# A change to a kernel

A Trainium2 kernel in Tile. Each change is traced through the code before it is run; then its result is given, and at the end why.

## The inputs

From the reference program:

~~~python
D_MODEL = 1024
BATCH = 1
SEQ = 256
DEPTH = 1
DEC_BATCH = 1
DEC_SEQ = 1024
PAST_LEN = 128
N_GROUPS = 4
D_POOL = D_MODEL
D_CONV = D_MODEL
D_FNET = D_MODEL
G_POOL = D_POOL // N_GROUPS
G_FNET = D_FNET // N_GROUPS
POOL_WINDOWS = (2, 4, 8, 16)
CONV_WIDTH = 31
CONV_PAD = CONV_WIDTH // 2
D_FF = 4 * D_MODEL
D_PLE = 256
N_BRANCH = 3
D_IN = D_POOL + 2 * D_CONV + D_FNET + N_BRANCH * D_MODEL
SPLITS = (D_POOL, D_POOL + 2 * D_CONV, D_POOL + 2 * D_CONV + D_FNET)
EPS = 1e-6
kernel_name = "hybrid_pool_conv_fourier_encoder"
_first_inputs = setup_inputs
_narrow_inputs = setup_inputs
~~~

The reference program's inputs, by name, type and shape:

~~~text
x_prompt: float32 [1, 256, 1024]
x_sample: float32 [1, 1024, 1024]
p_prompt: float32 [1, 1, 256, 256]
p_sample: float32 [1, 1, 1024, 256]
norm_mix_g: float32 [1, 1024]
w_in: float32 [1, 1024, 7168]
b_gate: float32 [1, 3072]
pool_w: float32 [1, 4, 256, 256]
pool_scale: float32 [1, 1024]
conv_w: float32 [1, 31, 1024]
conv_b: float32 [1, 1024]
conv_ln_g: float32 [1, 1024]
conv_ln_b: float32 [1, 1024]
conv_out_w: float32 [1, 1024, 1024]
fnet_w: float32 [1, 4, 256, 256]
w_o: float32 [1, 1024, 1024]
norm_ff_g: float32 [1, 1024]
w_ff1: float32 [1, 1024, 4096]
w_ff2: float32 [1, 4096, 1024]
norm_ple_g: float32 [1, 1024]
w_ple_gate: float32 [1, 1024, 1024]
w_ple_proj: float32 [1, 256, 1024]
final_norm_g: float32 [1024]
~~~

## The kernel

This version passes the check below.

~~~python
from collections import deque
import numpy as np
import concourse.bass as bass
import concourse.tile as tile
from concourse import mybir
F32 = mybir.dt.float32
F32R = mybir.dt.float32r
AF = mybir.ActivationFunctionType
ALU = mybir.AluOpType
P = 128
KT = 8
S = 1024
R = 256
T = S + R
SLOT = 1288
WIDE = 1328
GAP = 15
TAPS = 31
CW = S + GAP + R
NB = ((0, 512), (512, 512), (1024, 256))
EW, OW = 642, 638
EPS = 1e-6
V_GMIX, V_GFF, V_GPLE, V_GFIN, V_BG, V_PS, V_CB, V_LG, V_LB, V_CWT = 0, 8, 16, 24, 32, 56, 64, 72, 80, 88
NV = V_CWT + KT * TAPS
NEDGE = 4 * 40
NCONST = NV + P + 10 + 1 + NEDGE
class Weights:
    def __init__(self, nc, pool, units):
        self.nc, self.pool, self.units = nc, pool, units
        self.raw, self.split = {}, {}
        self.loaded = self.prepared = self.at = 0
    def load(self, upto):
        while self.loaded < min(upto, len(self.units)):
            i = self.loaded
            tiles = []
            for src in self.units[i][1:]:
                w = self.pool.tile([P, 1024], F32, tag="wr", bufs=2, name=f"wr{i}_{len(tiles)}")
                self.nc.sync.dma_start(out=w, in_=src)
                tiles.append(w)
            self.raw[i] = tiles
            self.loaded += 1
    def prepare(self, upto):
        nc = self.nc
        while self.prepared < min(upto, len(self.units)):
            i = self.prepared
            self.load(i + 1)
            raw = self.raw.pop(i)
            kind, eng = self.units[i][0][0], self.units[i][0][1]
            if kind != "w":
                nc.vector.tensor_tensor(
                    out=raw[0], in0=raw[0], in1=raw[1],
                    op=ALU.add if kind == "+" else ALU.subtract)
            hi = self.pool.tile([P, 1024], F32R, tag="wh", bufs=3, name=f"wh{i}")
            lo = self.pool.tile([P, 1024], F32R, tag="wl", bufs=3, name=f"wl{i}")
            if eng in "dq":
                nc.vector.tensor_copy(out=hi, in_=raw[0])
            else:
                nc.scalar.activation(out=hi, in_=raw[0], func=AF.Copy)
            (nc.gpsimd if eng in "pq" else nc.vector).tensor_tensor(
                out=lo, in0=raw[0], in1=hi[:, :].bitcast(F32), op=ALU.subtract)
            self.split[i] = (hi, lo)
            self.prepared += 1
    def next(self):
        i = self.at
        self.at += 1
        self.prepare(i + 1)
        self.prepare(i + 3)
        self.load(i + 5)
        return self.split.pop(i)
def trunk_tile(tc, nc, a):
    from contextlib import ExitStack
    with ExitStack() as ctx:
        _trunk(ctx, tc, nc, a)
def _trunk(ctx, tc, nc, a):
    cp = ctx.enter_context(tc.tile_pool(name="const", bufs=1))
    wp = ctx.enter_context(tc.tile_pool(name="wts", bufs=2))
    bp = ctx.enter_context(tc.tile_pool(name="big", bufs=1))
    dp = ctx.enter_context(tc.tile_pool(name="spill", bufs=1, space=bass.MemoryType.DRAM))
    pm = ctx.enter_context(tc.tile_pool(name="pm", bufs=2, space=bass.MemoryType.PSUM))
    pq = ctx.enter_context(tc.tile_pool(name="pq", bufs=2, space=bass.MemoryType.PSUM))
    ctx.enter_context(tc.manual_schedule(engines={mybir.EngineType.SP}))
    dve, act, pe, pool, sp = nc.vector, nc.scalar, nc.tensor, nc.gpsimd, nc.sync
    BUFS = dict(R=16, F=8, v=2, c=2, q=2, s=3)
    count = [0]
    def slot(tag, dt=F32, name="x"):
        count[0] += 1
        cols = WIDE if tag in "vc" else SLOT
        return bp.tile([P, cols], dt, tag=tag, bufs=BUFS[tag], name=f"{name}{count[0]}")
    def spill(cols, name):
        count[0] += 1
        return dp.tile([P, cols], F32, tag=f"{name}{count[0]}", name=f"d_{name}{count[0]}")
    def mm_psum():
        count[0] += 1
        return pm.tile([P, 1536], F32, tag="mm", name=f"mm{count[0]}")
    def sm_psum():
        count[0] += 1
        return pq.tile([P, 512], F32, tag="sm", name=f"sm{count[0]}")
    def f32(ap):
        return ap.bitcast(F32)
    cst = cp.tile([P, NCONST], F32, name="cst")
    o = NV
    ident = cst[:, o:o + P]
    o += P
    mhalf = cst[:, o:o + 10]
    o += 10
    ones_col = cst[:, o:o + 1]
    o += 1
    edge = cst[:, o:o + NEDGE]
    mean_col = cp.tile([P, 1], F32, name="mean_col")
    dve.memset(mean_col, 1.0 / 1024.0)
    def vec(base, i):
        return cst[:, base + i:base + i + 1]
    bg = deque()
    def pump(budget):
        while bg and budget > 0:
            try:
                budget -= next(bg[0])
            except StopIteration:
                bg.popleft()
    def drain():
        pump(1e9)
    def passes(ps, w, x, wc, xo, blocks, first, last):
        (wh, wl), (xh, xl) = w, x
        for n, (ww, xx) in enumerate(((wh, xh), (wh, xl), (wl, xh))):
            for po, xb, size in blocks:
                pe.matmul(ps[:, po:po + size], ww[:, wc:wc + P], xx[:, xo + xb:xo + xb + size],
                          start=first and n == 0, stop=last and n == 2)
    TB = tuple((b, b, n) for b, n in NB)
    def mtile(ps, w, xs, wcs, blocks=TB, xo=0, first=True, last=True):
        for j, (x, wc) in enumerate(zip(xs, wcs)):
            passes(ps, w, x, wc, xo, blocks, first and j == 0, last and j == len(xs) - 1)
    def split(src, tag, name, cols=T, lo_tag=None, eng=dve):
        hi = slot(tag, dt=F32R, name=name + "h")
        lo = slot(lo_tag or tag, dt=F32R, name=name + "l")
        act.activation(out=hi[:, :cols], in_=src[:, :cols], func=AF.Copy)
        eng.tensor_tensor(out=lo[:, :cols], in0=src[:, :cols], in1=f32(hi[:, :cols]), op=ALU.subtract)
        return hi, lo
    def token_stat(ss, dst, lo=0, hi=T):
        n0, n1 = lo // P, hi // P
        n = n1 - n0
        pc = sm_psum()
        for j in range(n):
            pe.matmul(pc[:, j:j + 1], ss[:, lo + j * P:lo + (j + 1) * P], ones_col, start=True, stop=True)
        count[0] += 1
        c = cp.tile([P, 10], F32, tag="cmp", bufs=2, name=f"cmp{count[0]}")
        r = cp.tile([P, 10], F32, tag="cmr", bufs=2, name=f"cmr{count[0]}")
        dve.tensor_scalar(out=c[:, :n], in0=pc[:, :n], scalar1=1.0 / 1024.0, scalar2=EPS,
                          op0=ALU.mult, op1=ALU.add)
        pool.tensor_tensor(out=r[:, :n], in0=c[:, :n], in1=mhalf[:, :n], op=ALU.pow)
        for j0 in range(0, n, 4):
            ps = sm_psum()
            m = min(4, n - j0)
            for j in range(m):
                pe.matmul(ps[:, j * P:(j + 1) * P], r[:, j0 + j:j0 + j + 1].to_broadcast([P, P]), ident,
                          start=True, stop=True)
            act.activation(out=dst[:, lo + j0 * P:lo + (j0 + m) * P], in_=ps[:, :m * P], func=AF.Copy)
    w_in = a["w_in"]
    units = [("wa", a["w_proj"][0]), ("wa", a["w_proj"][1])]
    units += [("wp", w_in[7 - i]) for i in range(8)]
    units += [("+a", w_in[24 + 2 * g], w_in[25 + 2 * g]) for g in range(4)]
    units += [("wa", a["w_sp"])]
    units += [("-a", w_in[24 + 2 * g], w_in[25 + 2 * g]) for g in range(4)]
    for i in range(8):
        units += [("wp", w_in[16 + i]), ("wp", w_in[8 + i])]
        units += [("wp", w_in[32 + 2 * i]), ("wp", w_in[33 + 2 * i])]
    units += [("wp", w_in[48 + i]) for i in range(8)]
    for i in range(4):
        units += [("wd", a["w_conv"][2 * i]), ("wd", a["w_conv"][2 * i + 1])]
        if i % 2 == 0:
            units.append(("wd", a["w_pool"][i // 2]))
    units += [("wa", a["w_fnet"][0]), ("wa", a["w_fnet"][1])]
    units += [("wd", a["w_o"][i]) for i in range(8)]
    for j in range(8):
        units += [("wd", a["w_ff1"][4 * j + i]) for i in range(4)]
        units += [("wd", a["w_ff2"][4 * j + i]) for i in range(4)]
    units += [("wq", a["w_gate"][i]) for i in range(8)] * 2
    W = Weights(nc, wp, units)
    K8 = [k * P for k in range(KT)]
    pt = []
    for k in range(2):
        t = slot("q", name="pT")
        sp.dma_start(out=t[:, :T], in_=a["pT"][k])
        pt.append(t)
        W.load(k + 1)
    F = []
    for k in range(KT):
        t = slot("F", name="xT")
        sp.dma_start(out=t[:, :T], in_=a["xT"][k])
        F.append(t)
    sp.dma_start(out=cst, in_=a["cst"])
    ph = [split(pt[k], "R", "p") for k in range(2)]
    ss = slot("c", name="ss")
    for k in range(KT):
        if k == 0:
            act.activation(out=ss[:, :T], in_=F[k][:, :T], func=AF.Square)
        else:
            sq = slot("v", name="sq")
            act.activation(out=sq[:, :T], in_=F[k][:, :T], func=AF.Square)
            dve.tensor_tensor(out=ss[:, :T], in0=ss[:, :T], in1=sq[:, :T], op=ALU.add)
    rb = cp.tile([P, T], F32, tag="rb", name="rb")
    proj_d = []
    for i in range(8):
        if i == 4:
            token_stat(ss, rb)
        if i % 4 == 0:
            w = W.next()
        ps = mm_psum()
        mtile(ps, w, ph, [k * 512 + (i % 4) * P for k in range(2)])
        st = slot("s", name="prj")
        act.activation(out=st[:, :T], in_=ps[:, :T], func=AF.Copy)
        d = spill(T, "proj")
        sp.dma_start(out=d, in_=st[:, :T])
        proj_d.append(d)
    X = []
    for k in range(KT):
        dve.scalar_tensor_tensor(out=F[k][:, :T], in0=F[k][:, :T], scalar=vec(V_GMIX, k), in1=rb,
                                 op0=ALU.mult, op1=ALU.mult)
        X.append(split(F[k], "R", "xn"))
    def fold(k):
        x = F[k]
        t = slot("s", name="fold")
        act.activation(out=t[:, 0:513:512], in_=x[:, 0:513:512], func=AF.Copy)
        dve.tensor_tensor(out=t[:, 1:512], in0=x[:, 1:512], in1=x[:, 1023:512:-1], op=ALU.add)
        yield .62
        dve.tensor_tensor(out=t[:, 513:1024], in0=x[:, 1:512], in1=x[:, 1023:512:-1], op=ALU.subtract)
        yield .62
        dve.tensor_tensor(out=x[:, 513:640], in0=x[:, 1025:1152], in1=x[:, 1279:1152:-1], op=ALU.add)
        dve.tensor_tensor(out=x[:, 642:769], in0=x[:, 1025:1152], in1=x[:, 1279:1152:-1], op=ALU.subtract)
        act.activation(out=x[:, 512:642:129], in_=x[:, 1024:1153:128], func=AF.Copy)
        act.activation(out=x[:, 640:641], in_=t[:, 256:257], func=AF.Copy)
        yield .4
        dve.tensor_tensor(out=x[:, 0:256], in0=t[:, 0:256], in1=t[:, 512:256:-1], op=ALU.add)
        dve.tensor_tensor(out=x[:, 256:512], in0=t[:, 0:256], in1=t[:, 512:256:-1], op=ALU.subtract)
        yield .67
        dve.tensor_tensor(out=x[:, 769:1024], in0=t[:, 513:768], in1=t[:, 1023:768:-1], op=ALU.subtract)
        dve.tensor_tensor(out=x[:, 1024:1280], in0=t[:, 513:769], in1=t[:, 1023:767:-1], op=ALU.add)
        yield .67
    pooled_d = [None] * 8
    def pooled(i, u):
        win = 1 + i // 2
        e = edge[:, (win - 1) * 40:win * 40]
        s, lo, hi = u, 0, 1304
        bufs = [slot("c", name="w1"), slot("c", name="w2")]
        for n in range(win):
            h = (0, 1, 2, 4)[n]
            d = bufs[n % 2]
            if n == 0:
                lo += 1
                dve.tensor_tensor(out=d[:, lo:hi], in0=s[:, lo - 1:hi - 1], in1=s[:, lo:hi], op=ALU.add)
            else:
                lo, hi = lo + h, hi - h
                dve.tensor_tensor(out=d[:, lo:hi], in0=s[:, lo - h:hi - h], in1=s[:, lo + h:hi + h], op=ALU.add)
            s = d
            yield 1.42
        for c0, c1, e0 in ((8, 16, 0), (1024, 1048, 8), (1288, 1296, 32)):
            dve.tensor_tensor(out=s[:, c0:c1], in0=s[:, c0:c1], in1=e[:, e0:e0 + c1 - c0], op=ALU.mult)
        r = bufs[win % 2]
        for c0, n, o0 in ((8, S, 0), (1040, R, S)):
            dve.scalar_tensor_tensor(out=r[:, o0:o0 + n], in0=s[:, c0:c0 + n], scalar=1.0 / (1 << win),
                                     in1=u[:, c0:c0 + n], op0=ALU.mult, op1=ALU.subtract)
        yield 1.8
        h, l = split(r, "q", "pl", eng=pool)
        dh, dl = spill(T, "plh"), spill(T, "pll")
        sp.dma_start(out=dh, in_=f32(h[:, :T]))
        sp.dma_start(out=dl, in_=f32(l[:, :T]))
        pooled_d[i] = (dh, dl)
        yield 1.42
    def interleaved(n):
        ws = [W.next() for _ in range(n)]
        pss = [mm_psum() for _ in range(n)]
        for k in range(KT):
            for w, ps in zip(ws, pss):
                passes(ps, w, X[k], K8[k], 0, TB, k == 0, k == KT - 1)
        return pss
    def single():
        w = W.next()
        ps = mm_psum()
        mtile(ps, w, X, K8)
        return ps
    def up_evac(i, ps):
        u = slot("v", name="up")
        for c0, c1 in ((0, 8), (1032, 1040), (1296, 1304)):
            pool.memset(u[:, c0:c1], 0.0)
        act.activation(out=u[:, 8:1032], in_=ps[:, :S], func=AF.Copy)
        act.activation(out=u[:, 1040:1296], in_=ps[:, S:T], func=AF.Copy)
        return u
    fold_q = [fold(k) for k in range(KT)]
    for i, ps in enumerate(interleaved(2)):
        bg.append(pooled(7 - i, up_evac(i, ps)))
        bg.append(fold_q.pop(0))
    pump(10)
    for i in range(2, 8):
        ps = single()
        bg.append(pooled(7 - i, up_evac(i, ps)))
        bg.append(fold_q.pop(0))
        pump(11)
    drain()
    Z = []
    for k in range(KT):
        Z.append(split(F[k], "svvcFFFF"[k], "z", lo_tag="ssqcFFFq"[k]))
    EB = ((0, 0, 322), (512, 322, 320))
    OB = ((0, 0, 320), (512, 320, 318))
    u_d = {}
    def u_evac(key, ps, blocks, cols):
        st = slot("F", dt=F32R, name="u")
        for po, xo, n in blocks:
            act.activation(out=st[:, xo:xo + n], in_=ps[:, po:po + n], func=AF.Copy)
            dve.tensor_tensor(out=st[:, cols + xo:cols + xo + n], in0=ps[:, po:po + n],
                              in1=f32(st[:, xo:xo + n]), op=ALU.subtract)
        d = spill(2 * cols, "u")
        sp.dma_start(out=d, in_=f32(st[:, :2 * cols]))
        u_d[key] = d
    ws = [W.next(), W.next()]
    pss = [mm_psum(), mm_psum()]
    for k in range(KT):
        for w, ps in zip(ws, pss):
            passes(ps, w, Z[k], K8[k], 0, EB, k == 0, k == KT - 1)
    for g in range(2):
        u_evac(("e", g), pss[g], EB, EW)
    for g in (2, 3, "sp"):
        w = W.next()
        ps = mm_psum()
        mtile(ps, w, Z, K8, EB)
        u_evac(("e", g), ps, EB, EW)
    for g in range(4):
        w = W.next()
        ps = mm_psum()
        mtile(ps, w, Z, K8, OB, xo=EW)
        u_evac(("o", g), ps, OB, OW)
    C = [None] * 8
    lsum = []
    def conv(i, v):
        acc = [slot("c", name="acc") for _ in range(2)]
        wt = lambda tap: vec(V_CWT, i * TAPS + tap)
        dve.tensor_scalar(out=acc[0][:, :CW], in0=v[:, 0:CW], scalar1=wt(0), scalar2=vec(V_CB, i),
                          op0=ALU.mult, op1=ALU.add)
        yield .9
        dve.tensor_scalar(out=acc[1][:, :CW], in0=v[:, 1:1 + CW], scalar1=wt(1), scalar2=None, op0=ALU.mult)
        yield .9
        for tap in range(2, TAPS):
            d = acc[tap % 2]
            dve.scalar_tensor_tensor(out=d[:, :CW], in0=v[:, tap:tap + CW], scalar=wt(tap), in1=d[:, :CW],
                                     op0=ALU.mult, op1=ALU.add)
            yield 1.48
        c = slot("F", name="vc")
        C[i] = c
        for o0, n, s0 in ((0, S, 0), (S, R, S + GAP)):
            dve.tensor_tensor(out=c[:, o0:o0 + n], in0=acc[0][:, s0:s0 + n], in1=acc[1][:, s0:s0 + n], op=ALU.add)
        yield 1.4
        if i == 0:
            t = slot("q", name="lsum")
            lsum.append(t)
            act.activation(out=t[:, :T], in_=c[:, :T], func=AF.Copy)
        else:
            t = lsum[0]
            dve.tensor_tensor(out=t[:, :T], in0=t[:, :T], in1=c[:, :T], op=ALU.add)
        yield 1.4
    def layernorm():
        t = lsum[0]
        mu = slot("v", name="mu")
        for b, n in NB:
            ps = sm_psum()
            pe.matmul(ps[:, :n], mean_col.to_broadcast([P, P]), t[:, b:b + n], start=True, stop=True)
            act.activation(out=mu[:, b:b + n], in_=ps[:, :n], func=AF.Copy)
        ss = slot("v", name="lss")
        yield .5
        for i in range(8):
            c = C[i]
            dve.tensor_tensor(out=c[:, :T], in0=c[:, :T], in1=mu[:, :T], op=ALU.subtract)
            yield 1.4
            if i == 0:
                act.activation(out=ss[:, :T], in_=c[:, :T], func=AF.Square)
            else:
                sq = slot("c", name="lsq")
                act.activation(out=sq[:, :T], in_=c[:, :T], func=AF.Square)
                dve.tensor_tensor(out=ss[:, :T], in0=ss[:, :T], in1=sq[:, :T], op=ALU.add)
                yield 1.4
        token_stat(ss, rb)
        for i in range(8):
            c = C[i]
            dve.tensor_tensor(out=c[:, :T], in0=c[:, :T], in1=rb, op=ALU.mult)
            yield 1.4
            sg = slot("c", name="sw")
            act.activation(out=c[:, :T], in_=c[:, :T], func=AF.Identity, scale=vec(V_LG, i), bias=vec(V_LB, i))
            act.activation(out=sg[:, :T], in_=c[:, :T], func=AF.Sigmoid)
            dve.tensor_tensor(out=c[:, :T], in0=c[:, :T], in1=sg[:, :T], op=ALU.mult)
            yield 1.4
    gate_d = []
    def gate(i):
        ps = single()
        st = slot("s", name="gt")
        act.activation(out=st[:, :T], in_=ps[:, :T], func=AF.Sigmoid, bias=vec(V_BG, i))
        d = spill(T, "gate")
        sp.dma_start(out=d, in_=st[:, :T])
        gate_d.append(d)
    for i in range(8):
        pg = single()
        sg = slot("s", name="sg")
        act.activation(out=sg[:, :T], in_=pg[:, :T], func=AF.Sigmoid)
        pump(13)
        pa = single()
        v = slot("v", name="vp")
        for c0 in (0, GAP + S, GAP + S + GAP + R):
            pool.memset(v[:, c0:c0 + GAP], 0.0)
        dve.tensor_tensor(out=v[:, GAP:GAP + S], in0=pa[:, :S], in1=sg[:, :S], op=ALU.mult)
        dve.tensor_tensor(out=v[:, 2 * GAP + S:2 * GAP + T], in0=pa[:, S:T], in1=sg[:, S:T], op=ALU.mult)
        bg.append(conv(i, v))
        pump(12)
        for n in range(2):
            gate(2 * i + n)
            pump(13)
    bg.append(layernorm())
    for i in range(16, 24):
        gate(i)
        pump(13)
    drain()
    def reload(d, tag="s", name="rl", cols=T, dt=F32):
        t = slot(tag, dt=dt, name=name)
        (pool if dt == F32R else sp).dma_start(out=t[:, :cols], in_=d)
        return t
    X = [split(C[k], "R", "sw") for k in range(KT)]
    M = [None] * 8
    wpool = None
    for g in range(4):
        pl = [tuple(reload(d, "vc"[k], "pl", dt=F32R) for d in pooled_d[2 * g + k]) for k in range(2)]
        gts = [reload(gate_d[8 + 2 * g + i], "q", "gt") for i in range(2)]
        pss = interleaved(2) if g == 0 else None
        for i in range(2):
            m = 2 * g + i
            ps = pss[i] if pss else single()
            M[m] = slot("F", name="m")
            dve.tensor_tensor(out=M[m][:, :T], in0=ps[:, :T], in1=gts[i][:, :T], op=ALU.mult)
        if g % 2 == 0:
            wpool = W.next()
        for i in range(2):
            m = 2 * g + i
            gt = reload(gate_d[m])
            ps = mm_psum()
            mtile(ps, wpool, pl, [(g % 2) * 512 + k * 256 + i * P for k in range(2)])
            dve.scalar_tensor_tensor(out=gt[:, :T], in0=ps[:, :T], scalar=vec(V_PS, m), in1=gt[:, :T],
                                     op0=ALU.mult, op1=ALU.mult)
            dve.tensor_tensor(out=M[m][:, :T], in0=M[m][:, :T], in1=gt[:, :T], op=ALU.add)
    D = []
    for i in range(6):
        t = slot("R", dt=F32R, name="dft")
        pool.dma_start(out=t, in_=a["dft"][i])
        D.append(t)
    def dft(name):
        return {
            "Ae": ((D[0], D[1]), 0, 258), "Be": ((D[0], D[1]), 774, 256),
            "Ao": ((D[2], D[3]), 0, 256), "Bo": ((D[2], D[3]), 512, 256), "pe": ((D[2], D[3]), 1024, 256),
        }[name]
    usp = reload(u_d[("e", "sp")], "R", "usp", 2 * EW, F32R)
    UP = {}
    def u_load(g):
        UP[g] = (reload(u_d[("e", g)], "R", "ue", 2 * EW, F32R), reload(u_d[("o", g)], "R", "uo", 2 * OW, F32R))
    wf = {}
    MW = {}
    def channel_map(g):
        if g % 2 == 0:
            wf[0] = W.next()
        w, b = wf[0], (g % 2) * 512
        mh, ml = slot("v", dt=F32R, name="mh"), slot("c", dt=F32R, name="ml")
        pm_ = sm_psum()
        for h in range(2):
            for k in range(2):
                co = h * 256 + k * P
                for n, (cw, ww) in enumerate(((co, w[0]), (co, w[1]), (co + 512, w[0]))):
                    pe.matmul(pm_[:, h * 256:(h + 1) * 256], D[5][:, cw:cw + P], ww[:, b + k * 256:b + (k + 1) * 256],
                              start=k == 0 and n == 0, stop=k == 1 and n == 2)
        ps_ = sm_psum()
        for k in range(2):
            for n in range(2):
                pe.matmul(ps_[:, :256], D[4][:, 1027 - g:1027 - g + P], w[n][:, b + k * 256:b + (k + 1) * 256],
                          start=k == 0 and n == 0, stop=k == 1 and n == 1)
        for src, n, o0 in ((pm_, 512, 0), (ps_, 256, 512)):
            act.activation(out=mh[:, o0:o0 + n], in_=src[:, :n], func=AF.Copy)
            dve.tensor_tensor(out=ml[:, o0:o0 + n], in0=src[:, :n], in1=f32(mh[:, o0:o0 + n]), op=ALU.subtract)
        MW[g] = (mh, ml)
    PAIRS = ((("e", 0), ("e", 128)), (("e", 256), ("e", 384)), (("e", 512), ("e", 514)),
             (("o", 127), ("o", 254)), (("o", 382), ("o", 510)), (("o", 0),))
    def channel_dft(g):
        ue, uo = UP.pop(g)
        mh, ml = MW.pop(g)
        pt_ = [slot("R", dt=F32R, name="pp") for _ in range(5)]
        loc = {}
        for j, pair in enumerate(PAIRS):
            ps = sm_psum()
            for q, (par, c0) in enumerate(pair):
                out = ps[:, q * 256:(q + 1) * 256]
                if par == "e":
                    terms = [(ue, EW, 0), (usp, EW, 512)]
                else:
                    terms = [(uo, OW, 256)]
                for n, (u, width, mo) in enumerate(terms):
                    for z, (uu, m) in enumerate(((0, mh), (0, ml), (width, mh))):
                        pe.matmul(out, u[:, uu + c0:uu + c0 + P], m[:, mo:mo + 256],
                                  start=n == 0 and z == 0, stop=n == len(terms) - 1 and z == 2)
                if j < 5:
                    loc[(par, c0)] = ((pt_[j], q * 256), (pt_[j], 512 + q * 256))
                else:
                    loc[(par, c0)] = ((pt_[0], 1024), (pt_[1], 1024))
            n = 256 * len(pair)
            (th, oh), (tl, ol) = loc[pair[0]]
            act.activation(out=th[:, oh:oh + n], in_=ps[:, :n], func=AF.Copy)
            dve.tensor_tensor(out=tl[:, ol:ol + n], in0=ps[:, :n], in1=f32(th[:, oh:oh + n]), op=ALU.subtract)
        return loc
    def position_dft(g, loc):
        for ct in range(2):
            m = 2 * g + ct
            gt = reload(gate_d[16 + m])
            ps = mm_psum()
            def term(out, key, hi, lo, first, last):
                (th, oh), (tl, ol) = loc[key]
                seq = [(th, oh, hi), (tl, ol, hi)]
                if lo is not None:
                    seq.append((th, oh, lo))
                for n, (t, off, c) in enumerate(seq):
                    pe.matmul(out, t[:, off + ct * P:off + (ct + 1) * P], c,
                              start=first and n == 0, stop=last and n == len(seq) - 1)
            def tab(i, o0, n):
                return D[i][:, o0:o0 + n], D[i + 1][:, o0:o0 + n]
            term(ps[:, 0:258], ("e", 0), *tab(0, 0, 258), True, False)
            term(ps[:, 0:258], ("e", 128), *tab(0, 258, 258), False, False)
            term(ps[:, 0:258], ("e", 514), D[0][:, 516:774], None, False, True)
            term(ps[:, 512:768], ("o", 127), *tab(0, 774, 256), True, False)
            term(ps[:, 512:768], ("o", 254), *tab(0, 1030, 256), False, True)
            term(ps[:, 768:1024], ("o", 382), *tab(2, 512, 256), True, False)
            term(ps[:, 768:1024], ("o", 510), *tab(2, 768, 256), False, True)
            term(ps[:, 1024:1280], ("e", 256), *tab(2, 0, 256), True, False)
            term(ps[:, 1024:1280], ("e", 384), *tab(2, 256, 256), False, True)
            term(ps[:, 1280:1536], ("e", 512), *tab(2, 1024, 256), True, False)
            term(ps[:, 1280:1536], ("e", 514), D[4][:, 0:256], None, False, False)
            term(ps[:, 1280:1536], ("o", 0), D[4][:, 256:512], D[4][:, 768:1024], False, True)
            bs = slot("q", name="bs")
            act.activation(out=bs[:, :512], in_=ps[:, 512:1024], func=AF.Copy)
            y = slot("q", name="y")
            act.activation(out=y[:, 512:513], in_=ps[:, 256:257], func=AF.Copy)
            dve.tensor_tensor(out=y[:, 0:512:2], in0=ps[:, 0:256], in1=bs[:, 0:256], op=ALU.subtract)
            dve.tensor_tensor(out=y[:, 1022:512:-2], in0=ps[:, 1:256], in1=bs[:, 1:256], op=ALU.add)
            dve.tensor_tensor(out=y[:, 1:512:2], in0=ps[:, 1024:1280], in1=bs[:, 256:512], op=ALU.subtract)
            dve.tensor_tensor(out=y[:, 1023:512:-2], in0=ps[:, 1024:1280], in1=bs[:, 256:512], op=ALU.add)
            act.activation(out=y[:, S:T], in_=ps[:, 1280:1536], func=AF.Copy)
            dve.tensor_tensor(out=y[:, :T], in0=y[:, :T], in1=gt[:, :T], op=ALU.mult)
            dve.tensor_tensor(out=M[m][:, :T], in0=M[m][:, :T], in1=y[:, :T], op=ALU.add)
    u_load(0)
    channel_map(0)
    for g in range(4):
        loc = channel_dft(g)
        if g < 3:
            u_load(g + 1)
            channel_map(g + 1)
        position_dft(g, loc)
    X = [split(M[k], "R", "mg") for k in range(KT)]
    H = [None] * 8
    ss = None
    def square_sum(i, ss, h, lo=0, hi=T, tag="v"):
        if ss is None:
            ss = slot(tag, name="hss")
            act.activation(out=ss[:, lo:hi], in_=h[:, lo:hi], func=AF.Square)
        else:
            sq = slot("q", name="hsq")
            act.activation(out=sq[:, lo:hi], in_=h[:, lo:hi], func=AF.Square)
            dve.tensor_tensor(out=ss[:, lo:hi], in0=ss[:, lo:hi], in1=sq[:, lo:hi], op=ALU.add)
        return ss
    def scaled_split(h, g, name):
        hi = slot("R", dt=F32R, name=name + "h")
        lo = slot("R", dt=F32R, name=name + "l")
        act.activation(out=hi[:, :T], in_=h[:, :T], func=AF.Copy, scale=g)
        dve.scalar_tensor_tensor(out=lo[:, :T], in0=h[:, :T], scalar=g, in1=f32(hi[:, :T]),
                                 op0=ALU.mult, op1=ALU.subtract)
        return hi, lo
    def h_evac(i, ps):
        nonlocal ss
        x = reload(a["xT"][i])
        H[i] = slot("F", name="h")
        dve.tensor_tensor(out=H[i][:, :T], in0=ps[:, :T], in1=x[:, :T], op=ALU.add)
        ss = square_sum(i, ss, H[i])
    for i, ps in enumerate(interleaved(2)):
        h_evac(i, ps)
    for i in range(2, 8):
        h_evac(i, single())
    X = [scaled_split(H[k], vec(V_GFF, k), "hn") for k in range(KT)]
    stat_pending = True
    for j in range(8):
        hid = []
        pss = interleaved(2) if j == 0 else []
        for i in range(4):
            if j == 0 and i < 2:
                ps = pss[i]
            else:
                ps = single()
            if stat_pending:
                token_stat(ss, rb)
                ss = None
                stat_pending = False
            t = slot("s", name="ff")
            dve.scalar_tensor_tensor(out=t[:, :T], in0=ps[:, :T], scalar=0.0, in1=rb, op0=ALU.max, op1=ALU.mult)
            act.activation(out=t[:, :T], in_=t[:, :T], func=AF.Square)
            hi = slot(("v", "v", "c", "c")[i], dt=F32R, name="hh")
            lo = slot(("q", "q", "s", "s")[i], dt=F32R, name="hl")
            act.activation(out=hi[:, :T], in_=t[:, :T], func=AF.Copy)
            dve.tensor_tensor(out=lo[:, :T], in0=t[:, :T], in1=f32(hi[:, :T]), op=ALU.subtract)
            hid.append((hi, lo))
        for q in range(4):
            w = W.next()
            pss2 = [mm_psum(), mm_psum()]
            for ks in ((0, 1, 2), (3,)):
                for n in range(2):
                    mtile(pss2[n], w, [hid[k] for k in ks], [k * 256 + n * P for k in ks],
                          first=ks[0] == 0, last=ks[-1] == 3)
            for n in range(2):
                h = H[2 * q + n]
                dve.tensor_tensor(out=h[:, :T], in0=h[:, :T], in1=pss2[n][:, :T], op=ALU.add)
    for i in range(8):
        ss = square_sum(i, ss, H[i])
    X = [scaled_split(H[k], vec(V_GPLE, k), "hp") for k in range(KT)]
    parts = ((0, 768, ((0, 0, 384), (512, 384, 384))), (768, T, ((0, 768, 512),)))
    def finish(lo, hi, fs):
        token_stat(fs, rb, lo, hi)
        yield .2
        for i in range(8):
            y = H[i]
            dve.scalar_tensor_tensor(out=y[:, lo:hi], in0=H[i][:, lo:hi], scalar=vec(V_GFIN, i), in1=rb[:, lo:hi],
                                     op0=ALU.mult, op1=ALU.mult)
            sp.dma_start(out=a["yT"][i][:, lo:hi], in_=y[:, lo:hi])
            yield 1.48 * (hi - lo) / T
    rb2 = slot("v", name="rb2")
    for n, (lo, hi, blocks) in enumerate(parts):
        fs = None
        for i in range(8):
            pj = slot("s", name="pj")
            sp.dma_start(out=pj[:, lo:hi], in_=proj_d[i][:, lo:hi])
            w = W.next()
            ps = mm_psum()
            mtile(ps, w, X, K8, blocks)
            if n == 0 and i == 0:
                token_stat(ss, rb2)
            t = slot("s", name="pg")
            for po, xo, m in blocks:
                dve.tensor_tensor(out=t[:, xo:xo + m], in0=ps[:, po:po + m], in1=rb2[:, xo:xo + m], op=ALU.mult)
            act.activation(out=t[:, lo:hi], in_=t[:, lo:hi], func=AF.Sigmoid)
            dve.tensor_tensor(out=t[:, lo:hi], in0=t[:, lo:hi], in1=pj[:, lo:hi], op=ALU.mult)
            dve.tensor_tensor(out=H[i][:, lo:hi], in0=H[i][:, lo:hi], in1=t[:, lo:hi], op=ALU.add)
            fs = square_sum(i, fs, H[i], lo, hi, "c" if n else "q")
            pump(1.5)
        bg.append(finish(lo, hi, fs))
    drain()
def _round12(x):
    m, e = np.frexp(x.astype(np.float32).astype(np.float64))
    return np.ldexp(np.round(m * 4096.0) / 4096.0, e).astype(np.float32)
def _dft_tables():
    t = np.zeros((6, P, SLOT), np.float64)
    lo = np.zeros((6, P, SLOT), bool)
    s = np.arange(P)[:, None].astype(np.float64)
    pi = np.pi
    def put(i, o, v):
        t[i, :, o:o + v.shape[1]] = v
    e = np.arange(258)[None, :]
    d = np.arange(256)[None, :]
    odd = 2 * d + 1
    for h in range(2):
        put(0, 258 * h, np.cos(2 * pi * (((s + 128 * h) * e) % 512) / 512) / 512)
    row = np.zeros((P, 258))
    row[126] = (1.0 - 2.0 * (e[0] % 2)) / 512
    put(0, 516, row)
    b = np.sin(2 * pi * (((s + 1) * d) % 512) / 512) / 512
    put(0, 774, b)
    b = np.sin(2 * pi * (((s + 128) * d) % 512) / 512) / 512
    b[0] = 0
    put(0, 1030, b)
    for h in range(2):
        put(2, 256 * h, np.cos(2 * pi * (((s + 128 * h) * odd) % 1024) / 1024) / 512)
        b = np.sin(2 * pi * (((s + 1 + 128 * h) * odd) % 1024) / 1024) / 512
        if h:
            b[127] /= 2
        put(2, 512 + 256 * h, b)
    put(2, 1024, np.cos(2 * pi * ((s * d) % 256) / 256) / 256)
    row = np.zeros((P, 256))
    row[127] = (1.0 - 2.0 * (d[0] % 2)) / 256
    put(4, 0, row)
    b = -np.sin(2 * pi * (((s + 1) * d) % 256) / 256) / 256
    b[127] = 0
    put(4, 256, b)
    c = np.arange(P)[None, :]
    for k in range(2):
        put(5, k * P, np.cos(2 * pi * (((s + 128 * k) * c) % 256) / 256))
        put(5, 256 + k * P, np.sin(2 * pi * (((s + 128 * k) * c) % 256) / 256))
    hi = _round12(t)
    low = _round12(t - hi)
    out = hi.copy()
    out[1], out[3] = low[0], low[2]
    out[4, :, 512:1024] = low[4, :, :512]
    out[4, :, 1024:] = 0
    out[4, :, 1027] = 1.0 - 2.0 * (np.arange(P) % 2)
    out[5, :, 512:1024] = low[5, :, :512]
    return out
def _edge_table():
    out = np.ones((4, 40), np.float32)
    for w in range(4):
        win = 2 << w
        h = win // 2
        def factor(size, t):
            cnt = min(t + h - 1, size - 1) - max(t - h, 0) + 1
            return win / cnt
        for j in range(8):
            out[w, j] = factor(S, j)
            out[w, 8 + j] = factor(S, S - 8 + j)
            out[w, 24 + j] = factor(R, j)
            out[w, 32 + j] = factor(R, R - 8 + j)
    return out.reshape(1, 160)
def _layout(i):
    f = np.float32
    def unit(w, m):
        return w.reshape(KT, P, m, P).transpose(2, 1, 0, 3).reshape(m, P, KT * P)
    out = {}
    out["xT"] = np.ascontiguousarray(np.concatenate([i["x_sample"][0], i["x_prompt"][0]], 0).T).reshape(KT, P, T)
    out["pT"] = np.ascontiguousarray(np.concatenate([i["p_sample"][0, 0], i["p_prompt"][0, 0]], 0).T).reshape(2, P, T)
    w = i["w_in"][0]
    wf = w[:, 3 * 1024:4 * 1024]
    cols = []
    mid = np.zeros((1024, P), f)
    for g in range(4):
        b = wf[:, g * 256:(g + 1) * 256]
        fold = np.zeros((1024, P), f)
        fold[:, 1:] = b[:, :128:-1]
        mid[:, g] = b[:, 128]
        cols += [b[:, :128], fold]
    out["w_in"] = unit(np.concatenate([w[:, :3 * 1024]] + cols + [w[:, 4 * 1024:]], 1), 56)
    out["w_sp"] = unit(mid, 1)[0]
    out["w_conv"] = unit(i["conv_out_w"][0], 8)
    out["w_o"] = unit(i["w_o"][0], 8)
    out["w_ff1"] = unit(i["w_ff1"][0], 32)
    out["w_gate"] = unit(i["w_ple_gate"][0], 8)
    out["w_ff2"] = i["w_ff2"][0].reshape(8, 4, P, 4, 256).transpose(0, 3, 2, 1, 4).reshape(32, P, 1024)
    out["w_proj"] = i["w_ple_proj"][0].reshape(2, P, 2, 512).transpose(2, 1, 0, 3).reshape(2, P, 1024)
    for name, src in (("w_pool", i["pool_w"][0]), ("w_fnet", i["fnet_w"][0])):
        out[name] = src.reshape(2, 2, 2, P, 256).transpose(0, 3, 1, 2, 4).reshape(2, P, 1024)
    def cols_of(v, n):
        return v.reshape(n, P).T
    cst = [cols_of(i[n], m) for n, m in (
        ("norm_mix_g", 8), ("norm_ff_g", 8), ("norm_ple_g", 8), ("final_norm_g", 8), ("b_gate", 24),
        ("pool_scale", 8), ("conv_b", 8), ("conv_ln_g", 8), ("conv_ln_b", 8))]
    cst.append(i["conv_w"][0].reshape(TAPS, KT, P).transpose(2, 1, 0).reshape(P, KT * TAPS))
    cst += [np.eye(P, dtype=f), np.full((P, 10), -0.5, f), np.ones((P, 1), f),
            np.broadcast_to(_edge_table(), (P, 160))]
    out["cst"] = np.concatenate(cst, 1)
    out["dft"] = _dft_tables()
    return {k: np.ascontiguousarray(v, dtype=f) for k, v in out.items()}
def kernel(**inputs):
    import concourse.bacc as bacc
    from concourse.bass_utils import run_bass_kernel_spmd
    arrays = _layout({k: np.asarray(v) for k, v in inputs.items()})
    nc = bacc.Bacc("TRN2", target_bir_lowering=False, num_devices=1)
    aps = {k: nc.dram_tensor(f"in_{k}", v.shape, F32, kind="ExternalInput").ap() for k, v in arrays.items()}
    aps["yT"] = nc.dram_tensor("out_yT", (KT, P, T), F32, kind="ExternalOutput").ap()
    with tile.TileContext(nc) as tc:
        trunk_tile(tc, nc, aps)
    res = run_bass_kernel_spmd(nc, [{f"in_{k}": v for k, v in arrays.items()}], core_ids=[0])
    y = res.results[0]["out_yT"].reshape(1024, T)
    return (np.ascontiguousarray(y[:, S:].T).reshape(1, R, 1024), np.ascontiguousarray(y[:, :S].T).reshape(1, S, 1024))
~~~

## The check

Each version is built for the chip and then run in the instruction-level simulator with its race detector on. The run must end, and the outputs must be finite and agree with the reference within bounds. A version can fail by a data race, a semaphore race, a deadlock, NaN or inf, wrong values, a read of memory that it has not written, or a refusal by the build. The simulator fills memory that was never written with NaN and refuses most reads of bytes that still belong to an earlier tile. Tile gives a tile its slot at its first write; tiles of one tag take their slots in the order in which the code first writes them, while other ready work may be reordered; a deadlock over slots is found when the kernel is built.

## Change 1, to the kernel above

~~~diff
--- before.py
+++ after.py
@@ -60,12 +60,11 @@
                 out=lo, in0=raw[0], in1=hi[:, :].bitcast(F32), op=ALU.subtract)
             self.split[i] = (hi, lo)
             self.prepared += 1
-    def next(self):
+    def next(self, ahead=2):
         i = self.at
         self.at += 1
-        self.prepare(i + 1)
-        self.prepare(i + 3)
-        self.load(i + 5)
+        self.prepare(i + 1 + ahead)
+        self.load(i + 3 + ahead)
         return self.split.pop(i)
 def trunk_tile(tc, nc, a):
     from contextlib import ExitStack
@@ -135,7 +134,7 @@
         act.activation(out=hi[:, :cols], in_=src[:, :cols], func=AF.Copy)
         eng.tensor_tensor(out=lo[:, :cols], in0=src[:, :cols], in1=f32(hi[:, :cols]), op=ALU.subtract)
         return hi, lo
-    def token_stat(ss, dst, lo=0, hi=T):
+    def token_stat(ss, dst, lo=0, hi=T, by_dma=True):
         n0, n1 = lo // P, hi // P
         n = n1 - n0
         pc = sm_psum()
@@ -147,6 +146,16 @@
         dve.tensor_scalar(out=c[:, :n], in0=pc[:, :n], scalar1=1.0 / 1024.0, scalar2=EPS,
                           op0=ALU.mult, op1=ALU.add)
         pool.tensor_tensor(out=r[:, :n], in0=c[:, :n], in1=mhalf[:, :n], op=ALU.pow)
+        if by_dma:
+            ps = sm_psum()
+            pe.matmul(ps[:n, :P], r[:, :n], ident, start=True, stop=True)
+            count[0] += 1
+            rt = cp.tile([10, P], F32, tag="cmt", bufs=1, name=f"cmt{count[0]}")
+            act.activation(out=rt[:n, :], in_=ps[:n, :P], func=AF.Copy)
+            d = dp.tile([1, T], F32, tag=f"rt{count[0]}", name=f"d_rt{count[0]}")
+            sp.dma_start(out=d[:, lo:hi].rearrange("o (j p) -> (o j) p", p=P), in_=rt[:n, :])
+            sp.dma_start(out=dst[:, lo:hi], in_=d[:, lo:hi].to_broadcast([P, hi - lo]))
+            return
         for j0 in range(0, n, 4):
             ps = sm_psum()
             m = min(4, n - j0)
@@ -164,10 +173,8 @@
         units += [("wp", w_in[16 + i]), ("wp", w_in[8 + i])]
         units += [("wp", w_in[32 + 2 * i]), ("wp", w_in[33 + 2 * i])]
     units += [("wp", w_in[48 + i]) for i in range(8)]
-    for i in range(4):
-        units += [("wd", a["w_conv"][2 * i]), ("wd", a["w_conv"][2 * i + 1])]
-        if i % 2 == 0:
-            units.append(("wd", a["w_pool"][i // 2]))
+    units += [("wd", a["w_conv"][i]) for i in range(4)] + [("wd", a["w_pool"][0])]
+    units += [("wd", a["w_conv"][i]) for i in range(4, 8)] + [("wd", a["w_pool"][1])]
     units += [("wa", a["w_fnet"][0]), ("wa", a["w_fnet"][1])]
     units += [("wd", a["w_o"][i]) for i in range(8)]
     for j in range(8):
@@ -201,7 +208,7 @@
     proj_d = []
     for i in range(8):
         if i == 4:
-            token_stat(ss, rb)
+            token_stat(ss, rb, by_dma=False)
         if i % 4 == 0:
             w = W.next()
         ps = mm_psum()
@@ -265,12 +272,14 @@
         sp.dma_start(out=dl, in_=f32(l[:, :T]))
         pooled_d[i] = (dh, dl)
         yield 1.42
-    def interleaved(n):
-        ws = [W.next() for _ in range(n)]
-        pss = [mm_psum() for _ in range(n)]
-        for k in range(KT):
-            for w, ps in zip(ws, pss):
-                passes(ps, w, X[k], K8[k], 0, TB, k == 0, k == KT - 1)
+    def pair(xs, blocks=TB):
+        ws = [W.next(), W.next(1)]
+        pss = [mm_psum(), mm_psum()]
+        for k in range(len(xs) + 2):
+            for n in range(2):
+                j = k - 2 * n
+                if 0 <= j < len(xs):
+                    passes(pss[n], ws[n], xs[j], K8[j], 0, blocks, j == 0, j == len(xs) - 1)
         return pss
     def single():
         w = W.next()
@@ -284,20 +293,28 @@
         act.activation(out=u[:, 8:1032], in_=ps[:, :S], func=AF.Copy)
         act.activation(out=u[:, 1040:1296], in_=ps[:, S:T], func=AF.Copy)
         return u
+    Z = []
+    def zsplit(k):
+        Z.append(split(F[k], "ssFFFFFF"[k], "z", lo_tag="svFqccqv"[k]))
+        yield 1.4
     fold_q = [fold(k) for k in range(KT)]
-    for i, ps in enumerate(interleaved(2)):
+    for i, ps in enumerate(pair(X)):
         bg.append(pooled(7 - i, up_evac(i, ps)))
         bg.append(fold_q.pop(0))
-    pump(10)
+    pump(12)
     for i in range(2, 8):
         ps = single()
-        bg.append(pooled(7 - i, up_evac(i, ps)))
-        bg.append(fold_q.pop(0))
-        pump(11)
+        u = up_evac(i, ps)
+        if i == 7:
+            bg.extend(zsplit(k) for k in range(3))
+        bg.append(pooled(7 - i, u))
+        if fold_q:
+            bg.append(fold_q.pop(0))
+        if i < 4:
+            bg.append(fold_q.pop(0))
+        pump(13)
+    bg.extend(zsplit(k) for k in range(3, KT))
     drain()
-    Z = []
-    for k in range(KT):
-        Z.append(split(F[k], "svvcFFFF"[k], "z", lo_tag="ssqcFFFq"[k]))
     EB = ((0, 0, 322), (512, 322, 320))
     OB = ((0, 0, 320), (512, 320, 318))
     u_d = {}
@@ -310,11 +327,7 @@
         d = spill(2 * cols, "u")
         sp.dma_start(out=d, in_=f32(st[:, :2 * cols]))
         u_d[key] = d
-    ws = [W.next(), W.next()]
-    pss = [mm_psum(), mm_psum()]
-    for k in range(KT):
-        for w, ps in zip(ws, pss):
-            passes(ps, w, Z[k], K8[k], 0, EB, k == 0, k == KT - 1)
+    pss = pair(Z, EB)
     for g in range(2):
         u_evac(("e", g), pss[g], EB, EW)
     for g in (2, 3, "sp"):
@@ -420,37 +433,59 @@
         return t
     X = [split(C[k], "R", "sw") for k in range(KT)]
     M = [None] * 8
-    wpool = None
-    for g in range(4):
-        pl = [tuple(reload(d, "vc"[k], "pl", dt=F32R) for d in pooled_d[2 * g + k]) for k in range(2)]
-        gts = [reload(gate_d[8 + 2 * g + i], "q", "gt") for i in range(2)]
-        pss = interleaved(2) if g == 0 else None
+    D = [None] * 6
+    wpool = {}
+    def pool_load(g):
+        tags = "RR" if g == 3 else "vc"
+        return [tuple(reload(d, tags[k], "pl", dt=F32R) for d in pooled_d[2 * g + k]) for k in range(2)]
+    def dft_load(i, tag):
+        D[i] = slot(tag, dt=F32R, name="dft")
+        pool.dma_start(out=D[i], in_=a["dft"][i])
+    def conv_out(m, ps, gt):
+        M[m] = slot("F", name="m")
+        dve.tensor_tensor(out=M[m][:, :T], in0=ps[:, :T], in1=gt[:, :T], op=ALU.mult)
+    def pool_out(g, pl, gts):
         for i in range(2):
             m = 2 * g + i
-            ps = pss[i] if pss else single()
-            M[m] = slot("F", name="m")
-            dve.tensor_tensor(out=M[m][:, :T], in0=ps[:, :T], in1=gts[i][:, :T], op=ALU.mult)
-        if g % 2 == 0:
-            wpool = W.next()
-        for i in range(2):
-            m = 2 * g + i
-            gt = reload(gate_d[m])
             ps = mm_psum()
-            mtile(ps, wpool, pl, [(g % 2) * 512 + k * 256 + i * P for k in range(2)])
+            mtile(ps, wpool[g // 2], pl, [(g % 2) * 512 + k * 256 + i * P for k in range(2)])
+            gt = gts[i]
             dve.scalar_tensor_tensor(out=gt[:, :T], in0=ps[:, :T], scalar=vec(V_PS, m), in1=gt[:, :T],
                                      op0=ALU.mult, op1=ALU.mult)
             dve.tensor_tensor(out=M[m][:, :T], in0=M[m][:, :T], in1=gt[:, :T], op=ALU.add)
-    D = []
-    for i in range(6):
-        t = slot("R", dt=F32R, name="dft")
-        pool.dma_start(out=t, in_=a["dft"][i])
-        D.append(t)
+    steps = [("c", 0), ("c", 2), ("p", 0), ("c", 4), ("p", 1), ("c", 6), ("p", 2), ("p", 3)]
+    def step_load(n):
+        kind, i = steps[n]
+        if kind == "c":
+            return [reload(gate_d[8 + i + j], "s", "gt") for j in range(2)]
+        return [reload(gate_d[2 * i + j], "s", "gt") for j in range(2)], pool_load(i)
+    ahead = step_load(0)
+    dft_load(5, "q")
+    dft_load(4, "q")
+    for n, (kind, i) in enumerate(steps):
+        now = ahead
+        if kind == "c":
+            if n + 1 < len(steps):
+                ahead = step_load(n + 1)
+            if i == 0:
+                for j, ps in enumerate(pair(X)):
+                    conv_out(j, ps, now[j])
+            else:
+                for j in range(2):
+                    conv_out(i + j, single(), now[j])
+        else:
+            if i % 2 == 0:
+                wpool[i // 2] = W.next()
+            if n + 1 < len(steps):
+                ahead = step_load(n + 1)
+            pool_out(i, now[1], now[0])
     def dft(name):
         return {
             "Ae": ((D[0], D[1]), 0, 258), "Be": ((D[0], D[1]), 774, 256),
             "Ao": ((D[2], D[3]), 0, 256), "Bo": ((D[2], D[3]), 512, 256), "pe": ((D[2], D[3]), 1024, 256),
         }[name]
-    usp = reload(u_d[("e", "sp")], "R", "usp", 2 * EW, F32R)
+    usp = slot("R", dt=F32R, name="usp")
+    pool.dma_start(out=usp[:4, :2 * EW], in_=u_d[("e", "sp")][:4, :])
     UP = {}
     def u_load(g):
         UP[g] = (reload(u_d[("e", g)], "R", "ue", 2 * EW, F32R), reload(u_d[("o", g)], "R", "uo", 2 * OW, F32R))
@@ -493,8 +528,9 @@
                 else:
                     terms = [(uo, OW, 256)]
                 for n, (u, width, mo) in enumerate(terms):
+                    rows = 4 if u is usp else P
                     for z, (uu, m) in enumerate(((0, mh), (0, ml), (width, mh))):
-                        pe.matmul(out, u[:, uu + c0:uu + c0 + P], m[:, mo:mo + 256],
+                        pe.matmul(out, u[:rows, uu + c0:uu + c0 + P], m[:rows, mo:mo + 256],
                                   start=n == 0 and z == 0, stop=n == len(terms) - 1 and z == 2)
                 if j < 5:
                     loc[(par, c0)] = ((pt_[j], q * 256), (pt_[j], 512 + q * 256))
@@ -544,6 +580,8 @@
             dve.tensor_tensor(out=y[:, :T], in0=y[:, :T], in1=gt[:, :T], op=ALU.mult)
             dve.tensor_tensor(out=M[m][:, :T], in0=M[m][:, :T], in1=y[:, :T], op=ALU.add)
     u_load(0)
+    for i in range(4):
+        dft_load(i, "R")
     channel_map(0)
     for g in range(4):
         loc = channel_dft(g)
@@ -554,12 +592,12 @@
     X = [split(M[k], "R", "mg") for k in range(KT)]
     H = [None] * 8
     ss = None
-    def square_sum(i, ss, h, lo=0, hi=T, tag="v"):
+    def square_sum(i, ss, h, lo=0, hi=T, tag="v", sq_tag="q"):
         if ss is None:
             ss = slot(tag, name="hss")
             act.activation(out=ss[:, lo:hi], in_=h[:, lo:hi], func=AF.Square)
         else:
-            sq = slot("q", name="hsq")
+            sq = slot(sq_tag, name="hsq")
             act.activation(out=sq[:, lo:hi], in_=h[:, lo:hi], func=AF.Square)
             dve.tensor_tensor(out=ss[:, lo:hi], in0=ss[:, lo:hi], in1=sq[:, lo:hi], op=ALU.add)
         return ss
@@ -576,24 +614,22 @@
         H[i] = slot("F", name="h")
         dve.tensor_tensor(out=H[i][:, :T], in0=ps[:, :T], in1=x[:, :T], op=ALU.add)
         ss = square_sum(i, ss, H[i])
-    for i, ps in enumerate(interleaved(2)):
+    for i, ps in enumerate(pair(X)):
         h_evac(i, ps)
     for i in range(2, 8):
         h_evac(i, single())
     X = [scaled_split(H[k], vec(V_GFF, k), "hn") for k in range(KT)]
-    stat_pending = True
+    token_stat(ss, rb)
+    ss = None
+    XP = []
     for j in range(8):
         hid = []
-        pss = interleaved(2) if j == 0 else []
+        pss = pair(X) if j == 0 else []
         for i in range(4):
             if j == 0 and i < 2:
                 ps = pss[i]
             else:
                 ps = single()
-            if stat_pending:
-                token_stat(ss, rb)
-                ss = None
-                stat_pending = False
             t = slot("s", name="ff")
             dve.scalar_tensor_tensor(out=t[:, :T], in0=ps[:, :T], scalar=0.0, in1=rb, op0=ALU.max, op1=ALU.mult)
             act.activation(out=t[:, :T], in_=t[:, :T], func=AF.Square)
@@ -612,12 +648,12 @@
             for n in range(2):
                 h = H[2 * q + n]
                 dve.tensor_tensor(out=h[:, :T], in0=h[:, :T], in1=pss2[n][:, :T], op=ALU.add)
-    for i in range(8):
-        ss = square_sum(i, ss, H[i])
-    X = [scaled_split(H[k], vec(V_GPLE, k), "hp") for k in range(KT)]
+                if j == 7:
+                    XP.append(scaled_split(h, vec(V_GPLE, 2 * q + n), "hp"))
+                    ss = square_sum(2 * q + n, ss, h, tag="s", sq_tag="R" if q < 3 else "q")
     parts = ((0, 768, ((0, 0, 384), (512, 384, 384))), (768, T, ((0, 768, 512),)))
     def finish(lo, hi, fs):
-        token_stat(fs, rb, lo, hi)
+        token_stat(fs, rb, lo, hi, by_dma=lo == 0)
         yield .2
         for i in range(8):
             y = H[i]
@@ -626,16 +662,18 @@
             sp.dma_start(out=a["yT"][i][:, lo:hi], in_=y[:, lo:hi])
             yield 1.48 * (hi - lo) / T
     rb2 = slot("v", name="rb2")
+    token_stat(ss, rb2)
     for n, (lo, hi, blocks) in enumerate(parts):
         fs = None
+        pss = pair(XP, blocks) if n == 0 else []
         for i in range(8):
             pj = slot("s", name="pj")
             sp.dma_start(out=pj[:, lo:hi], in_=proj_d[i][:, lo:hi])
-            w = W.next()
-            ps = mm_psum()
-            mtile(ps, w, X, K8, blocks)
-            if n == 0 and i == 0:
-                token_stat(ss, rb2)
+            if i < len(pss):
+                ps = pss[i]
+            else:
+                ps = mm_psum()
+                mtile(ps, W.next(), XP, K8, blocks)
             t = slot("s", name="pg")
             for po, xo, m in blocks:
                 dve.tensor_tensor(out=t[:, xo:xo + m], in0=ps[:, po:po + m], in1=rb2[:, xo:xo + m], op=ALU.mult)
~~~

### Trace

1. Hunks in order.
- `Weights.next(ahead=2)`: prepares to i+1+ahead, loads to i+3+ahead; tags wr (2), wh and wl (3).
- `token_stat(by_dma=True)`: one matmul to `ps[:n, :P]`, a `cmt` tile, a DRAM row, a broadcast DMA into `dst`.
- Units: conv 0-3, pool 0, conv 4-7, pool 1.
- `pair` replaces `interleaved`, with the second tile two k-steps behind.
- `zsplit` generators: hi tags `"ssFFFFFF"`, lo tags `"svFqccqv"`.
- Conv/pool phase: `steps`, gates in tag s, pool tiles in v/c or R, `dft_load(5, "q")` and `dft_load(4, "q")`.
- `usp` loads only 4 rows; channel_dft uses `rows`.
- `dft_load(i, "R")` for 0..3 after `u_load(0)`.
- `square_sum` gains `sq_tag`; the FF statistic is moved; `XP` is built inside j == 7; the final gate uses `pair(XP, blocks)`.

2. Weight pipeline. With ahead=2 the calls are prepare(i+3), load(i+5), as before. In `pair`, `W.next()` at i makes i, i+1, i+2 live, which is three wh slots; `W.next(1)` at i+1 prepares to i+3 exclusive, so nothing new. Raw units i+3 and i+4 fill both wr slots. No fourth split tile is requested before the pair's matmuls. This closes.

3. `token_stat` by DMA. `pe.matmul(ps[:n, :P], r[:, :n], ident)` gives r.T @ I, an [n, 128] tile with row j the 128 tokens of block j. The row goes to `d[:, lo:hi]` in (j p) order, the same token order as `dst`. The matmul output (512 bytes per partition) lies in one PSUM bank, and ScalarE evacuates it, which is legal. The DMA read of `d` depends on the DMA write of the same tile. The Trainium skill's DMA page says two DMAs on one queue are not ordered and need the first's semaphore; both go through a tracked pool tile `d`, so Tile adds that wait. The first call uses `by_dma=False` and the last half-range too. For lo=0, hi=768, n is 6, within the 10 rows of `rt`. This closes.

4. Z tags. Folds: 2 at i=0,1, then two each at i=2,3 and one each at i=4,5, so all 8 are queued before the zsplits at i=7. Z[0] takes s,s; Z[1] takes s,v; Z[2] takes F,F in the slots of F[0] and F[1], whose last readers are zsplits 0 and 1. Z[3] F,q; Z[4] F,c; Z[5] F,c; Z[6] F,q; Z[7] F,v. Totals: s 3, v 2, c 2, q 2, F 7, all within `BUFS`. F then has one slot left for `u_evac`, which spills and releases. v for Z[1] comes after up(6) is consumed by a pooled generator queued earlier. This closes.

5. Steps c0, c2, p0, c4, p1, c6, p2, p3 against SP's fixed order. At n=0 two s tiles hold gates 8 and 9; `step_load(1)` takes the third slot for gate 10, and gate 11 waits for `conv_out(0)`. That needs units already prepared by the previous gates' `W.next()`, not a later SP transfer. At n=3, gate 3 waits for `conv_out(4)`, whose unit 5 was prepared by `next` at unit 3. At n=6, gate 7 waits for `pool_out(2)`; its unit 9 was loaded by earlier calls. `pool_load(3)` takes four R slots, free since the last conv matmul of c6 released X. wpool[0] is unit 4, live across units 5 and 6; unit 7 can take unit 5's slot, and 4 is freed at p1 before 7 is used. This closes.

6. The q tag in this phase. `lsum` is finished, so `dft_load(5, "q")` and `dft_load(4, "q")` occupy both slots (`q=2`, and `BUFS` is not in the diff). Who still reads these tiles? `channel_map(g)` reads `D[5][:, cw:cw + P]` and `D[4][:, 1027 - g:...]` for g up to 3. `position_dft(g)` reads `D[4][:, 0:256]`, `D[4][:, 256:512]` and `D[4][:, 768:1024]` for every g and ct. So D[4] lives until the matmuls of position_dft(3), ct=1.

7. Does anything else want q meanwhile? `position_dft` has `bs = slot("q", name="bs")` and `y = slot("q", name="y")`. The hunk near there shows only added `dft_load` lines; the hunk headers' offsets step from +35 to +36 by the `rows` line alone, so these two lines stand unchanged. Formerly D was six R tiles and q was empty here.

8. First trip, g=0, ct=0. Twelve terms write `ps` (mm, bufs 2). `act.activation(out=bs[:, :512], ...)` is the first write of `bs` and needs a q slot. Holders: D[5] and D[4]. Could reordering free D[5]? Its last read is in channel_map(3). The matmuls of position_dft(0) for ct=0 and ct=1 can fill both mm tiles and release loc 0; channel_dft(1) may then go. position_dft(1) needs a third mm tile, and both wait for evacuation through `bs`. The first writes of sm tiles are in code order, so channel_map(3)'s follow channel_dft(2)'s. channel_dft(2) needs 5 more R slots: D[0..3] 4, usp 1, loc 1's 5, ue/uo of group 2 two, plus 5 is 17 of 16. So channel_map(3) cannot run and D[5] is not released.

9. Could it be escaped even if D[5] were released? `bs` would take that slot; `y` is live together with `bs` (`in1=bs[:, 0:256]` while writing `y`), so `y` needs D[4]'s slot. D[4]'s last read is in position_dft(3), whose mm tile needs the first `ps` evacuated, and `ps` is last read while writing `y`. The cycle is y → D[4] release → position_dft(3) matmuls → mm slot → y. It holds on every schedule.

10. Remaining places, briefly. `usp` rows: `mid[:, g]` fills output columns 0..3 of the unit, so only partitions 0..3 are non-zero, and K=4 reads only the four loaded rows. In j == 7, `square_sum` uses s for `ss` and R or q for squares; `XP` takes 16 R slots while X's are released after the last FF1 matmul. For q < 3, squares 1..5 use R: at most 6 XP pairs plus one is 13, while squares 6 and 7 use q. These close as to slots.

11. Weighing. The changed DFT placement starves tag q: two long-lived tiles against two temporaries needed while they live. Nothing earlier was found to fail. The build's slot scheduling should find no way forward at `bs` or `y` of position_dft(0), a certain deadlock ahead of any run. The forecast is D.

Verdict before the run: it deadlocks (chance of passing: 3 in 100).

### Result

The version deadlocked.

~~~text
DeadlockException: Deadlock detected!
Tile rl467_6989 (needed by I-6990, InstDMACopy from kernel.py::432) is waiting for a slot of tag 's' of pool 'big' (bufs=3); all of that tag's slots are held by rl438_6737, rl442_6785, rl463_6941.
Tile mm464_6943 (needed by I-6944, InstMatmult from kernel.py::555) is waiting for a slot of tag 'mm' of pool 'pm' (bufs=2); all of that tag's slots are held by mm439_6739, mm443_6787.
Tile uo483_7113 (needed by I-7114, InstDMACopy from kernel.py::432) is waiting for a slot of tag 'R' of pool 'big' (bufs=16); all of that tag's slots are held by dft413_6597, dft414_6599, dft415_6601, dft416_6603, pp446_6833, pp447_6834, pp448_6835, pp449_6836, pp450_6837, pp471_7037, pp472_7038, pp473_7039, pp474_7040, pp475_7041, ue482_7111, usp410_6591.
Tile y441_6776 (needed by I-6777, InstActivation from kernel.py::574) is waiting for a slot of tag 'q' of pool 'big' (bufs=2); all of that tag's slots are held by bs440_6774, dft355_5701.
Tile wh74_7602 (needed by I-7604, InstTensorCopy from kernel.py::56) is waiting for a slot of tag 'wh' of pool 'wts' (bufs=3); all of that tag's slots are held by wh71_6605, wh72_6911, wh73_7437.
Tile sm503_7270 (needed by I-7271, InstMatmult from kernel.py::533) is waiting for a slot of tag 'sm' of pool 'pq' (bufs=2); all of that tag's slots are held by sm501_7240, sm502_7255.
If the tiles on a line above must be live at the same time, raise bufs= for their tag or give some of them another tag.
  line 795, in kernel: with tile.TileContext(nc) as tc:
~~~

## Trying a fix

Steps 7 and 9 found this cycle: `y441_6776` waits for tag q, held by `bs440_6774` and `dft355_5701`, which is `D[4]`. `mm464_6943` waits behind `mm439_6739` and `mm443_6787`. Moving `bs` and `y` to tag s removes the wait and keeps both early loads.

~~~diff
--- before.py
+++ after.py
@@ -569,7 +569,7 @@
             term(ps[:, 1280:1536], ("e", 514), D[4][:, 0:256], None, False, False)
             term(ps[:, 1280:1536], ("o", 0), D[4][:, 256:512], D[4][:, 768:1024], False, True)
-            bs = slot("q", name="bs")
+            bs = slot("s", name="bs")
             act.activation(out=bs[:, :512], in_=ps[:, 512:1024], func=AF.Copy)
-            y = slot("q", name="y")
+            y = slot("s", name="y")
             act.activation(out=y[:, 512:513], in_=ps[:, 256:257], func=AF.Copy)
             dve.tensor_tensor(out=y[:, 0:512:2], in0=ps[:, 0:256], in1=bs[:, 0:256], op=ALU.subtract)
~~~

`gt`, `bs` and `y` fill exactly the three s slots. The next `gt` takes the slot of `bs` once `y` no longer reads it, so SP's fixed order waits only for earlier work. Weights for the current group precede these reloads. Tile sizes and the SBUF total stay as they are. The remaining risk is a fault in the later `XP` and statistic code, or wrong values from the four-row `usp`, hidden so far by the failed build. Chance of passing: 82 in 100.

The patched version passed the check.

The run confirms that with `bs` and `y` in tag s the build finds an order and the outputs agree; it was not made on a chip. The patch cures the fault, because q then serves only the two tables in this loop. Its cost is that `bs` and `y` take s slots in which later gate reloads could wait ready, so the next `gt` must wait for one of them. Loading `D[4]` and `D[5]` into R with the other four tables is another place to mend; it was not run, and it would give up the early loads of these two.

## Why change 1 failed

Tile hands a slot over only after the holder's last use. `D[4]` is read until the matmuls of `position_dft(3)`, so even when `D[5]` has been released after `channel_map(3)`, q has one slot for `bs` and `y`, which are live together. Both must finish before the last reader of `D[4]` can run. The `q=2` entry of `BUFS` sets the limit. Before the change all six `D` tiles were in tag R, so `position_dft` had q to itself.

On a chip. The build stops while the instructions are being ordered, so no program exists and nothing reaches a chip.

The trace in hindsight. Step 9 decided it: it holds even with the slot of `D[5]` released, which is what the message shows.

Step 8 is false: "plus 5 is 17 of 16. So channel_map(3) cannot run and D[5] is not released." `ue` of group 2 is last read at j=2, when three pp tiles exist: 4+1+5+2+3 = 15. Without `ue` and with two more it is 16. pp471 to pp475 all appear in the message, and sm501 and sm502, tiles of `channel_dft(3)`, show that `channel_map(3)` was done.

Step 2's "Raw units i+3 and i+4 fill both wr slots" does not hold for `pair(Z, EB)`: at its first `next`, unit i+3 is a `"+a"` unit whose two raw tiles fill both wr slots alone. The deadlock does not turn on this.

The slot conclusions of steps 2, 4, 5 and 10 are consistent with the patched version passing.

To carry over. When long-lived tiles are moved into a tag, list every other tile of that tag first written before their last read, and check whether that last read needs one of those tiles finished. Count slots at each first write, releasing tiles already past their last read.
